# A change to a kernel

A Trainium2 kernel in Tile. Each change is traced through the code before it is run; then its result is given, and at the end why.

## The inputs

From the reference program:

~~~python
D_MODEL = 1024
BATCH = 1
SEQ = 256
DEPTH = 1
MEM_LEN = 256
SSM_WIDTH = 512
SSM_GROUP = 16
SSM_GROUPS = SSM_WIDTH // SSM_GROUP
SSM_STATE = 64
DSA_HEADS = 8
DSA_HEAD_DIM = 64
IDX_HEADS = 4
IDX_DIM = 64
IDX_TOPK_MAX = 256
Q_BLOCK = 128
MEM_HEADS = 4
MEM_HEAD_DIM = 128
N_BRANCHES = 3
ROPE_THETA = 10000.0
N_GROUPS = 4
EXPERTS_PER_GROUP = 8
N_EXPERTS = N_GROUPS * EXPERTS_PER_GROUP
TOP_K_EXPERTS = 2
EXPERT_FF = 512
EPS = 1e-6
IN_SPLITS = (SSM_WIDTH, DSA_HEADS * DSA_HEAD_DIM, DSA_HEAD_DIM, DSA_HEAD_DIM, IDX_HEADS * IDX_DIM, IDX_DIM, IDX_HEADS, MEM_HEADS * MEM_HEAD_DIM, N_BRANCHES * D_MODEL)
IN_COLS = sum(IN_SPLITS)
kernel_name = 'hybrid_s5_dsa_memxattn_hmoe'
F32 = jnp.float32
~~~

The reference program's inputs, by name, type and shape:

~~~text
x: float32 [1, 256, 1024]
mem: float32 [1, 256, 1024]
positions: int32 [1, 256]
g_mix: float32 [1, 1024]
g_mem: float32 [1, 1024]
w_in: float32 [1, 1024, 5060]
lam_re: float32 [1, 32, 64]
lam_im: float32 [1, 32, 64]
log_dt: float32 [1, 32]
b_re: float32 [1, 32, 64, 16]
b_im: float32 [1, 32, 64, 16]
c_re: float32 [1, 32, 16, 64]
c_im: float32 [1, 32, 16, 64]
d_skip: float32 [1, 512]
w_glu: float32 [1, 512, 512]
g_q: float32 [1, 64]
g_k: float32 [1, 64]
g_qm: float32 [1, 128]
g_km: float32 [1, 128]
w_mem_kv: float32 [1, 1024, 1024]
w_up_ssm: float32 [1, 512, 1024]
w_up_dsa: float32 [1, 512, 1024]
w_up_mem: float32 [1, 512, 1024]
w_out: float32 [1, 1024, 1024]
g_ffn: float32 [1, 1024]
w_group: float32 [1, 1024, 4]
b_group: float32 [1, 4]
w_expert: float32 [1, 1024, 32]
b_expert: float32 [1, 4, 8]
w_gate: float32 [1, 32, 1024, 512]
w_up: float32 [1, 32, 1024, 512]
w_down: float32 [1, 32, 512, 1024]
~~~

## The kernel

This version passes the check below. Parts that the changes do not touch are left out, as marked.

~~~python
from contextlib import ExitStack
import numpy as np
import concourse.bass as bass
import concourse.tile as tile
from concourse import mybir
from concourse._compat import with_exitstack
F32 = mybir.dt.float32
F32R = mybir.dt.float32r
BF16 = mybir.dt.bfloat16
I32 = mybir.dt.int32
I16 = mybir.dt.int16
U16 = mybir.dt.uint16
AF = mybir.ActivationFunctionType
ALU = mybir.AluOpType
AX = mybir.AxisListType
PSUM = bass.MemoryType.PSUM
D = 1024
T = 256
EPS = 1e-6
NE = 32
FF = 512
CAP = 32
TWO_PI = 6.283185307179586
PI_LO = 3.1415925
MAGIC = 12582912.0
# ... lines 26 to 28 left out
RSQRT_MAGIC = float(0x5F3759DF)
NEG = -3.0e38
MARK = -3.4e38
THR = -3.35e38
MS = 128.0 ** -0.5
SLOT = 2048
PAR = dict(ord=('qm', 'km', 'vm'), ra=1.0, rm=1.0, ring=(1, 2, 15, 23, 22), b=[2.6], pg=(3,), pm=4, ml=3, a0=8.0, s0=0.0, m0=5.0, warm=9, warm2=5, warm3=[3, 1])
NSLOT = 25
GEN = (1, 2, 3, 4, 5, 6, 10, 11, 12, 16, 18, 21)
FIXED = [s for s in range(NSLOT) if s not in GEN]
def _offsets(widths):
    off, o = {}, 0
    for k, w in widths.items():
        off[k] = (o, o + w)
        o += w
    return off, o
_EARLY = dict(halfpi=1, mask4=4, dskip=4, lre=16, lim=16, ldt=16, inv=32, iota=256, ident=128, gq=64,
              gk=64, gqm=128, gkm=128)
_LATE = dict(gffn=8, gff=8, bias=36, wr=288, tri=128, ones=128)
E_OFF, E_END = _offsets(_EARLY)
L_OFF, L_END = _offsets(_LATE)
MISC = 7 * 256 - E_END - 16
@with_exitstack
def hybrid_kernel(ctx: ExitStack, tc: tile.TileContext, A: dict, out: bass.AP, dbg=None):
    nc = tc.nc
    dbg = dbg or {}
    V, G, S, PE, SP = nc.vector, nc.gpsimd, nc.scalar, nc.tensor, nc.sync
    def dump(name, ap):
        if name in dbg:
            SP.dma_start(dbg[name], ap)
    def dump_sum(name, hi, lo):
        if name in dbg:
            t = sl(23, 0, 1024, b=4, t=T)
            V.tensor_tensor(t, hi, lo, ALU.add)
            SP.dma_start(dbg[name], t)
    pool = ctx.enter_context(tc.tile_pool(name="pool", bufs=1))
    arena = pool.tile([128, len(FIXED), SLOT], F32, name="arena")
    cur = {}
    def new(s, dt=F32):
        if s in GEN:
            cur[s] = pool.tile([128, SLOT], dt, tag=f"s{s}", name=f"s{s}")
    early = pool.tile([128, E_END], F32, name="early")
    g8 = pool.tile([128, 2, 8], F32, name="g8")
    misc = pool.tile([128, MISC], F32, name="misc")
    used = [0]
    def mi(*shape):
        n = int(np.prod(shape))
        v = misc[:, used[0]:used[0] + n]
        used[0] += n
        assert used[0] <= MISC, used[0]
        return v if len(shape) == 1 else v.rearrange("p (a b) -> p a b", a=shape[0])
    def sl(s, off, n, /, **dims):
        v = (cur[s] if s in GEN else arena[:, FIXED.index(s)])[:, off:off + n]
        if dims:
            names = list(dims)
            v = v.rearrange("p (" + " ".join(names) + ") -> p " + " ".join(names), **{k: dims[k] for k in names[:-1]})
        return v
    def ec(k):
        return early[:, E_OFF[k][0]:E_OFF[k][1]]
    ident, iota, halfpi = ec("ident"), ec("iota"), ec("halfpi")
    pp = ExitStack()
    PJ = pp.enter_context(tc.tile_pool(name="PJ", bufs=3, space=PSUM))
    MM = pp.enter_context(tc.tile_pool(name="MM", bufs=1, space=PSUM))
    AT = pp.enter_context(tc.tile_pool(name="AT", bufs=2, space=PSUM))
    SS = pp.enter_context(tc.tile_pool(name="SS", bufs=2, space=PSUM))
    def ss():
        return SS.tile([128, 512], F32, tag="ss", name="ss")
    def pj():
        return PJ.tile([128, 512], F32, tag="pj", name="pj")
    def mm():
        return MM.tile([128, 512], F32, tag="mm", name="mm")
    def at():
        return AT.tile([128, 512], F32, tag="at", name="at")
    x_tok = sl(0, 0, 2048, t=2, d=D)
    for s_ in (1, 2, 3, 4):
        new(s_, F32R)
    for s_ in (5, 6, 16, 18, 21):
        new(s_)
    hT = [sl(s, 0, 2048, k=8, t=T) for s in (1, 2)]
    mT = [sl(s, 0, 2048, k=8, t=T) for s in (3, 4)]
    xT_raw, mT_raw = sl(5, 0, 2048, k=8, t=T), sl(6, 0, 2048, k=8, t=T)
    RAW, SPL = (7, 8, 9), (10, 11, 12)
    places = {"gd": 5, "gm": 3, "gs": 4, "yd": 6, "ym": 16, "ys": 21, "ysp": 18}
    made = {}
    def gate(n):
        if "g" + n not in made:
            new(places["g" + n])
            made["g" + n] = sl(places["g" + n], 0, 2048, t=2, d=D)
        return made["g" + n]
    def pair_of(n):
        if n not in made:
            new(places[n], F32R)
            made[n] = [sl(places[n], 1024 * i, 1024, k=4, t=T) for i in range(2)]
        return made[n]
    toks = [sl(*at_, 1024, t=2, c=512) for at_ in ((0, 0), (0, 1024), (13, 1024))]
    qT, qiT = sl(14, 0, 1024, k=4, t=T), sl(14, 1024, 512, k=2, t=T)
    kbd = sl(14, 1536, 512)
    a_tok, kibd, sneg = sl(15, 0, 904, t=2, c=452), sl(15, 904, 512), sl(15, 1416, 512, t=2, s=T)
    kmT, qmT = sl(16, 0, 1024, k=4, t=T), sl(16, 1024, 1024, k=4, t=T)
    vm, uT = sl(17, 0, 1024, t=2, c=512), sl(17, 1024, 1024, k=4, t=T)
    lC, lAB = sl(18, 0, 1024).rearrange("p (g k h) -> p g k h", g=16, k=2), \
        sl(18, 1024, 1024).rearrange("p (q w s) -> p q w s", q=4, w=2)
    mem_tok = sl(5, 0, 2048, t=2, d=D)
    sms = [sl(22, 1024 * i, 1024, h=4, s=T) for i in range(2)]
    PTs = [sl(23, 1024 * i, 1024).rearrange("p (k h q) -> p k h q", k=2, h=4) for i in range(2)]
    caus, cneg = sl(24, 0, 512, t=2, s=T), sl(24, 512, 512, t=2, s=T)
    Zp = [sl(24, 1024 + 512 * i, 512).rearrange("p (g r h) -> p g r h", g=16, r=2) for i in range(2)]
    SP.dma_start(g8, A["g8"])
    SP.dma_start(xT_raw[:, 0:2], A["xT"][:, 0:2])
    warm = sl(24, 0, 512).bitcast(BF16)
    G.memset(warm, 0.0)
    S.activation(warm[:, 512:513], warm[:, 0:1], AF.Copy, scale=1.0)
    wps = at()
    for _ in range(PAR["warm"]):
        PE.matmul(wps, lhsT=warm[:, 0:128], rhs=warm[:, 0:512], start=True, stop=True)
# ... lines 144 to 146 left out
    def job(name, lhs, srcs, w, evac):
        j = dict(name=name, lhs=lhs, srcs=srcs, w=w, evac=evac, kts=4 * len(srcs), w2={}, ps=None, done=False)
        jobs.append(j)
        for i in range(2 * len(srcs)):
            if i % 2 == 0:
                halves_q.append((j, i // 2))
            quarters.append((j, i, len(halves_q) - 1))
        return j
    nload = [0]
    def load_half(n):
        while nload[0] <= n and nload[0] < len(halves_q):
            j, i = halves_q[nload[0]]
            dst = sl(RAW[nload[0] % 3], 0, 4 * j["w"], k=4, w=j["w"])
            if nload[0] == 0:
                for k in range(0, 4, 2):
                    SP.dma_start(dst[:, k:k + 2], j["srcs"][i][:, k:k + 2])
                    if k == 0:
                        SP.dma_start(xT_raw[:, 2:4], A["xT"][:, 2:4])
            else:
                SP.dma_start(dst, j["srcs"][i])
            nload[0] += 1
# ... lines 168 to 173 left out
        src = sl(RAW[hc % 3], 2 * w * (i % 2), 2 * w)
# ... lines 175 to 182 left out
        j, i, _ = quarters[q]
# ... lines 184 to 189 left out
        for k, tt in [(k, tt) for tt in range(2) for k in range(2)] if last else \
# ... lines 191 to 202 left out
    rx, rm, rxh = mi(2), mi(2), mi(2)
    def scaled(dst, r):
        def ev(tt, ps):
            S.activation(dst[:, tt, :], ps, AF.Copy, scale=r[:, tt:tt + 1])
        return ev
    def gated(n, nh):
        def ev(tt, ps):
            S.activation(gate(n)[:, tt, 512 * nh:512 * nh + 512], ps, AF.Tanh, scale=rxh[:, tt:tt + 1])
        return ev
    def halves(ap):
        return [ap[:, 0:4, :], ap[:, 4:8, :]]
    mg = sl(20, 0, 2048, t=2, d=D)
    mgT = []
    tg = sl(19, 0, 1024, t=2, c=512)
    def merge(n, nh, first):
        def ev(tt, ps):
            gt = gate(n)[:, tt, 512 * nh:512 * nh + 512]
            m = mg[:, tt, 512 * nh:512 * nh + 512]
            if first:
                V.scalar_tensor_tensor(m, gt, 1.0, ps, ALU.add, ALU.mult)
            else:
                V.scalar_tensor_tensor(gt, gt, 1.0, ps, ALU.add, ALU.mult)
                (V if n == "m" else G).tensor_tensor(m, m, gt, ALU.add)
        return ev
    def glu_ev(tt, ps):
        S.activation(tg[:, tt, :], ps, AF.Tanh, scale=0.5)
    def out_ev(nh):
        def ev(tt, ps):
            xs = x_tok[:, tt, 512 * nh:512 * nh + 512]
            V.scalar_tensor_tensor(xs, ps, 0.5, xs, ALU.mult, ALU.add)
        return ev
# ... lines 234 to 241 left out
    def gates(n, b):
        return [job("g" + n, hT, halves(A["w_g"][2 * b + nh]), 512, gated(n, nh)) for nh in range(2)]
    def ups(n, b):
        return [job(n, lambda: pair_of("y" + n), [A["w_upb"][b, nh]], 512, merge(n, nh, n == "d")) for nh in range(2)]
# ... lines 246 to 262 left out
    def load_memory():
        mem_there["done"] = True
        SP.dma_start(mT_raw, A["memT"])
        SP.dma_start(mem_tok, A["mem"].rearrange("(t p) d -> p t d", p=128))
    def split_T(dst, raw, g):
        for k in range(8):
            yield 0.4
            S.activation(dst[0][:, k], raw[:, k], AF.Copy, scale=g[:, k:k + 1])
            V.scalar_tensor_tensor(dst[1][:, k], raw[:, k], g[:, k:k + 1], dst[0][:, k], ALU.mult, ALU.subtract)
    junk = mi(64).bitcast(BF16)
    junk_x = sl(23, 1536, 512).bitcast(BF16)
    def sumsq(dst, src):
        for tt in range(2):
            S.activation(junk_x, src[:, tt, :], AF.Square, accum_out=dst[:, tt:tt + 1])
    newton = mi(3, 16)
    newton_n = [0]
    def inv_sqrt(v, n):
        w = v.shape[1]
        b = newton_n[0] % 2
        newton_n[0] += 1
        h, y, t = (newton[:, i, 8 * b:8 * b + w] for i in range(3))
        V.tensor_scalar(v, v, 1.0 / n, EPS, ALU.mult, ALU.add)
        V.tensor_scalar(y.bitcast(I32), v.bitcast(I32), -0.5, RSQRT_MAGIC, ALU.mult, ALU.add)
        V.tensor_scalar_mul(h, v, -0.5)
        for i in range(3):
            V.tensor_tensor(t, y, y, ALU.mult)
            V.tensor_tensor(t, t, h, ALU.mult)
            V.scalar_tensor_tensor(v if i == 2 else y, t, 1.5, y, ALU.add, ALU.mult)
    for n_, _ in enumerate(split_T(hT, xT_raw, g8[:, 0])):
        if n_ in (1, 3):
            split(n_ // 2)
    sumsq(rx, x_tok)
    inv_sqrt(rx, D)
    V.tensor_scalar_mul(rxh, rx, 0.5)
    def reduce_angle(a, k):
        V.tensor_scalar(k, a, 1.0 / TWO_PI, MAGIC, ALU.mult, ALU.add)
        V.tensor_scalar(k, k, MAGIC, None, ALU.subtract)
        for c in (CW1, CW2, CW3):
            V.scalar_tensor_tensor(a, k, -c, a, ALU.mult, ALU.add)
        V.tensor_scalar(a, a, PI_LO, -PI_LO, ALU.min, ALU.max)
# ... lines 303 to 314 left out
        S.activation(cth, thk, AF.Sin, scale=-1.0, bias=halfpi)
# ... lines 316 to 351 left out
    rope_t = {}
    for n_, nm in enumerate("qki"):
        rope_t[nm] = [sl(23, 768 + 256 * n_ + 128 * i, 128, t=2, c=64) for i in range(2)]
    def positions():
        V.tensor_copy(pc_f, posc)
        def parts(src, n, o):
            r = src.bitcast(U16).rearrange("p (n two) -> p n two", two=2)
            s = src.bitcast(I16).rearrange("p (n two) -> p n two", two=2)
            lo, hi = sl(13, o, n), sl(13, o + n, n)
            V.tensor_copy(lo, r[:, :, 0])
            V.tensor_copy(hi, s[:, :, 1])
            return lo, hi
        prl, prh = parts(posr, T, 0)
        pcl, pch = parts(posc, 2, 512)
        for tt in range(2):
            d1, d2 = sl(13, 1024, 256), sl(13, 1280, 256)
            G.tensor_scalar(d1, prh, pch[:, tt:tt + 1], 65536.0, ALU.subtract, ALU.mult)
            G.tensor_scalar(d2, prl, pcl[:, tt:tt + 1], None, ALU.subtract)
            G.tensor_tensor(d1, d1, d2, ALU.add)
            V.tensor_scalar(caus[:, tt, :], d1, 0.0, None, ALU.is_le)
            V.tensor_scalar(cneg[:, tt, :], caus[:, tt, :], 1.0, -NEG, ALU.subtract, ALU.mult)
        yield 2.0
        ang, angk, sin_t, cos_t = (sl(23, 64 * i, 64, t=2, c=32) for i in range(4))
        for tt in range(2):
            V.tensor_scalar_mul(ang[:, tt, :], ec("inv"), pc_f[:, tt:tt + 1])
        reduce_angle(ang, angk)
        S.activation(sin_t, ang, AF.Sin)
        S.activation(angk, ang, AF.Abs)
        S.activation(cos_t, angk, AF.Sin, scale=-1.0, bias=halfpi)
        yield 0.8
        for nm, g in (("i", None), ("k", ec("gk")), ("q", ec("gq"))):
            C, Sn = rope_t[nm]
            if g is None:
                V.tensor_copy(C[:, :, 0:32], cos_t)
                V.tensor_copy(C[:, :, 32:64], cos_t)
                V.tensor_scalar_mul(Sn[:, :, 0:32], sin_t, -1.0)
                V.tensor_copy(Sn[:, :, 32:64], sin_t)
            else:
                g1 = g[:, 0:32].unsqueeze(1).to_broadcast([128, 2, 32])
                g2 = g[:, 32:64].unsqueeze(1).to_broadcast([128, 2, 32])
                V.tensor_tensor(C[:, :, 0:32], cos_t, g1, ALU.mult)
                V.tensor_tensor(C[:, :, 32:64], cos_t, g2, ALU.mult)
                V.scalar_tensor_tensor(Sn[:, :, 0:32], sin_t, -1.0, g2, ALU.mult, ALU.mult)
                V.tensor_tensor(Sn[:, :, 32:64], sin_t, g1, ALU.mult)
        yield 1.0
    def rope(dst, src, tab, tt, nh, tmp):
        C, Sn = tab[0][:, tt, :], tab[1][:, tt, :]
        t = tmp.rearrange("p (h d) -> p h d", d=64)[:, :nh, :]
        Sb = [Sn[:, 32 * i:32 * i + 32].unsqueeze(1).to_broadcast([128, nh, 32]) for i in range(2)]
        V.tensor_tensor(t[:, :, 0:32], src[:, :, 32:64], Sb[0], ALU.mult)
        V.tensor_tensor(t[:, :, 32:64], src[:, :, 0:32], Sb[1], ALU.mult)
        V.tensor_tensor(dst, src, C.unsqueeze(1).to_broadcast([128, nh, 64]), ALU.mult)
        V.tensor_tensor(dst, dst, t, ALU.add)
    hst = mi(16)
    def head_rms(src, nh, dh, sq, st, gb=None):
        if sq is None:
            for h in range(nh):
                S.activation(junk[:, 0:dh], src[:, h, :], AF.Square, accum_out=st[:, h:h + 1])
        else:
            sq = sq.rearrange("p (h d) -> p h d", d=dh)[:, :nh, :]
            S.activation(sq, src, AF.Square)
            V.tensor_reduce(st, sq, AX.X, ALU.add)
        inv_sqrt(st, dh)
        V.tensor_tensor(src, src, st.unsqueeze(2).to_broadcast([128, nh, dh]), ALU.mult)
        if gb is not None:
            G.tensor_tensor(src, src, gb.unsqueeze(1).to_broadcast([128, nh, dh]), ALU.mult)
    def cols(tt):
        return slice(tt * 128, tt * 128 + 128)
    def transposed(src, n, ps=None):
        ps = at() if ps is None else ps
        for j in range(n):
            PE.transpose(ps[:, 128 * j:128 * j + 128], src[:, 128 * j:128 * j + 128], ident)
        return ps
# ... lines 425 to 428 left out
    def tables(hb):
        b = hbuf[hb % 2]
        m, k = b["v"]
        for j in range(2):
            g = 2 * hb + j
            G.tensor_scalar(k[:, j], iota, turn[:, g:g + 1], MAGIC, ALU.mult, ALU.add)
            G.tensor_scalar(m[:, j], iota, turn[:, g:g + 1], 0.0, ALU.mult, ALU.add)
        G.tensor_scalar(k, k, 1.0, -MAGIC, ALU.mult, ALU.add)
        G.tensor_tensor(m, m, k, ALU.subtract)
        S.activation(b["st"], m, AF.Sin, scale=6.283185)
        S.activation(b["ct"], m, AF.Abs)
        S.activation(b["ct"], b["ct"], AF.Sin, scale=-6.283185, bias=halfpi)
    def ssm():
        yield from ssm_params()
        tables(0)
        yield Ju
        for tt in range(2):
            ps = transposed(toks[0][:, tt, :], 4, ss())
            S.copy(uT[:, :, cols(tt)], ps.rearrange("p (b t) -> p b t", b=4))
        yield 0.1
        for hb in range(8):
            b = hbuf[hb % 2]
            blk, rp = hb // 2, hb % 2
            if rp == 0:
                ps = ss()
                for w in range(2):
                    PE.transpose(ps[:, 128 * w:128 * w + 128], Zp[w].rearrange("p g r h -> p (g r h)")[
                        :, 128 * blk:128 * blk + 128], ident)
                Zp_done["done"] = blk == 3
                for q in range(4):
                    S.activation(lAB[:, q].rearrange("p w s -> p (w s)"), ps[:, 0:256], AF.Copy,
                                 scale=ec("mask4")[:, q:q + 1])
                yield 0.1
            RE, IM = ss(), ss()
            for w, ps in ((0, RE), (1, IM)):
                for j in range(2):
                    PE.matmul(ps[:, 256 * j:256 * j + 256], lhsT=lAB[:, 2 * rp + j, w, :], rhs=uT[:, blk, :],
                              start=True, stop=True)
            RE, IM = (p.rearrange("p (j t) -> p j t", j=2) for p in (RE, IM))
            ct, st, v, z = b["ct"], b["st"], b["v"], b["z"]
            if hb < 7:
                tables(hb + 1)
            V.tensor_tensor(v[0], RE, ct, ALU.mult)
            V.tensor_tensor(z[0], IM, st, ALU.mult)
            G.tensor_tensor(v[0], v[0], z[0], ALU.add)
            yield 1.2
            V.tensor_tensor(v[1], IM, ct, ALU.mult)
            V.tensor_tensor(z[1], RE, st, ALU.mult)
            G.tensor_tensor(v[1], v[1], z[1], ALU.subtract)
            yield 1.2
            for w in range(2):
# ... lines 480 to 498 left out
            else:
                for o, src in ((0, yhalf), (64, yps[:, 0:T])):
                    r = slice(o, o + 64)
                    V.scalar_tensor_tensor(uT[r, blk, :], uT[r, blk, :], ec("dskip")[r, blk:blk + 1], src[r],
                                           ALU.mult, ALU.add)
                yield 0.7
        dump("yssm", uT)
        S.activation(uT, uT, AF.Gelu_apprx_tanh)
        hi, lo = pair_of("ysp")
        S.copy(hi, uT)
        V.tensor_tensor(lo, uT, hi, ALU.subtract)
        yield 1.2
        yield Jglu
        for tt in range(2):
            ps = transposed(tg[:, tt, :], 4, ss()).rearrange("p (b t) -> p b t", b=4)
            u = uT[:, :, cols(tt)]
            V.scalar_tensor_tensor(u, ps, 1.0, u, ALU.add, ALU.mult)
            hi, lo = (v[:, :, cols(tt)] for v in pair_of("ys"))
            S.activation(hi, u, AF.Copy, scale=0.5)
            V.scalar_tensor_tensor(lo, u, 0.5, hi, ALU.mult, ALU.subtract)
        dump_sum("ysT", *pair_of("ys"))
        yield 2.4
    mx, ssum = mi(16), mi(16)
    topk_done, mem_done, mem_normed, Zp_done = (dict(done=False) for _ in range(4))
    def softmax(sm, m, scale, s4):
        V.tensor_scalar_mul(m, m, -scale)
        for j in range(4):
            S.activation(sm[:, j, :], sm[:, j, :], AF.Exp, bias=m[:, j:j + 1], scale=scale, accum_out=s4[:, j:j + 1])
        V.reciprocal(s4, s4)
        for j in range(4):
            (G if j in PAR['pg'] else V).tensor_scalar_mul(sm[:, j, :], sm[:, j, :], s4[:, j:j + 1])
    def p_transposed(sm, PT, new_ps):
        for kt in range(2):
            ps = new_ps()
            for j in range(4):
                PE.transpose(ps[:, 128 * j:128 * j + 128], sm[:, j, kt * 128:kt * 128 + 128], ident)
            S.copy(PT[:, kt], ps.rearrange("p (b t) -> p b t", b=4))
    def y_split(n, h, c, ps):
        hi, lo = (v[:, h, c] for v in pair_of("y" + n))
        S.copy(hi, ps)
        V.tensor_tensor(lo, ps, hi, ALU.subtract)
    def attention():
        yield from positions()
        G.memset(kbd, 0.0)
        G.memset(kibd, 0.0)
        yield Ja
        for tt in range(2):
            c = cols(tt)
            qk = sl(22, 512 * tt, 512, h=8, d=64)
            tmp = sl(22, 1024, 512)
            rope(qk[:, 0:5, :], a_tok[:, tt, 128:448].rearrange("p (h d) -> p h d", h=5), rope_t["i"], tt, 5, tmp)
            G.tensor_copy(qk[:, 5, :], qk[:, 4, :])
            yield 1.6
            ksrc = a_tok[:, tt, 0:64].rearrange("p (h d) -> p h d", h=1)
            head_rms(ksrc, 1, 64, sl(22, 1536, 64), hst[:, 8 * tt:8 * tt + 1])
            rope(qk[:, 6:7, :], ksrc, rope_t["k"], tt, 1, tmp)
            G.tensor_copy(qk[:, 7, :], qk[:, 6, :])
            yield 1.0
            ps = transposed(sl(22, 512 * tt, 512), 4)
            V.tensor_copy(qiT[:, :, c], ps[:, 0:256].rearrange("p (b t) -> p b t", b=2))
            for o in range(2):
                h = slice(64 * o, 64 * o + 64)
                S.copy(kibd[h, 256 * o + 128 * tt:256 * o + 128 * tt + 128], ps[h, 256:384])
                S.copy(kbd[h, 256 * o + 128 * tt:256 * o + 128 * tt + 128], ps[h, 384:512])
            yield 0.4
        iscs = []
        for tt in range(2):
            r = sms[tt]
            for hp in range(2):
                ps = at()
                PE.matmul(ps, lhsT=qiT[:, hp, cols(tt)], rhs=kibd, start=True, stop=True)
                S.activation(r[:, 2 * hp:2 * hp + 2, :].rearrange("p h s -> p (h s)"), ps, AF.Relu)
            wi = hst[:, 8 * tt:8 * tt + 4]
            V.tensor_scalar_mul(wi, a_tok[:, tt, 448:452], 0.0625)
            isc = sl(13, 256 * tt, 256)
            V.tensor_scalar_mul(isc, r[:, 0, :], wi[:, 0:1])
# ... lines 575 to 581 left out
        for tt in range(2):
# ... lines 583 to 587 left out
            V.scalar_tensor_tensor(isc, isc, THR, caus[:, tt, :], ALU.is_le, ALU.mult)
            V.tensor_scalar(sneg[:, tt, :], isc, 1.0, -NEG, ALU.subtract, ALU.mult)
            yield 0.5
        dump("sneg", sneg)
        topk_done["done"] = True
        yield Jq
        for tt in range(2):
            src = toks[1][:, tt, :].rearrange("p (h d) -> p h d", h=8)
            head_rms(src, 8, 64, sl(22, 512 * tt, 512), hst[:, 8 * tt:8 * tt + 8])
            yield 1.5
            qr = sl(22, 512 * tt, 512, h=8, d=64)
            rope(qr, src, rope_t["q"], tt, 8, sl(22, 1024 + 512 * tt, 512))
            yield 1.9
            ps = transposed(sl(22, 512 * tt, 512), 4)
            S.copy(qT[:, :, cols(tt)], ps.rearrange("p (b t) -> p b t", b=4))
            yield 0.1
        dump("qT", qT)
        v_tok = a_tok[:, :, 64:128]
        def scores(tt, h4):
            sm, m = sms[h4], mx[:, 8 + 4 * h4:12 + 4 * h4]
            for i in range(2):
                ps = at()
                PE.matmul(ps, lhsT=qT[:, 2 * h4 + i, cols(tt)], rhs=kbd, start=True, stop=True)
                for o in range(2):
                    V.tensor_tensor_reduce(sm[:, 2 * i + o, :], ps[:, 256 * o:256 * o + 256], sneg[:, tt, :], 1.0,
                                           MARK, ALU.add, ALU.max, m[:, 2 * i + o:2 * i + o + 1])
                yield 0.7
            softmax(sm, m, 0.125, ssum[:, 8 * tt + 4 * h4:8 * tt + 4 * h4 + 4])
            yield 1.2
        def values(tt, h4):
            PT = PTs[h4]
            p_transposed(sms[h4], PT, at)
            yield 0.1
            ps = at().rearrange("p (h t) -> p h t", h=4)[:, 0:2]
            for i in range(2):
                for o in range(2):
                    for kt in range(2):
                        PE.matmul(ps[64 * o:64 * o + 64, i, :], lhsT=v_tok[:, kt, :], rhs=PT[:, kt, 2 * i + o, :],
                                  start=kt == 0, stop=kt == 1)
            yield mem_done
            y_split("d", slice(2 * h4, 2 * h4 + 2), cols(tt), ps)
            yield 0.4
        its = [(tt, h4) for tt in range(2) for h4 in range(2)]
        yield from scores(*its[0])
        for n in range(4):
            if n < 3:
                yield from scores(*its[n + 1])
            yield from values(*its[n])
        dump_sum("ydT", *pair_of("yd"))
    hst_m, mx_m, ss_m = mi(16), mi(8), mi(8)
    def memory():
        sumsq(rm, mem_tok)
        inv_sqrt(rm, D)
        yield from split_T(mT, mT_raw, g8[:, 1])
        for J, tok, dst, g in ((Jkm, toks[0], kmT, "gkm"), (Jqm, toks[2], qmT, "gqm")):
            yield J
            for tt in range(2):
                head_rms(tok[:, tt, :].rearrange("p (h d) -> p h d", h=4), 4, 128, None, hst_m[:, 8 * tt:8 * tt + 4], ec(g))
                yield 1.0
                ps = transposed(tok[:, tt, :], 4, mm())
                S.copy(dst[:, :, cols(tt)], ps.rearrange("p (b t) -> p b t", b=4))
                yield 0.1
        mem_normed["done"] = True
        yield Jvm
        PT = sl(6, 0, 2048).rearrange("p (k h q) -> p k h q", k=2, h=4)
        for tt in range(2):
            sm, m = sl(5, 1024 * tt, 1024, h=4, s=T), mx_m[:, 4 * tt:4 * tt + 4]
            for h2 in range(2):
                ps = mm()
                for i in range(2):
                    PE.matmul(ps[:, 256 * i:256 * i + 256], lhsT=qmT[:, 2 * h2 + i, cols(tt)], rhs=kmT[:, 2 * h2 + i, :],
                              start=True, stop=True)
                pv = ps.rearrange("p (h s) -> p h s", h=2)
                V.tensor_reduce(m[:, 2 * h2:2 * h2 + 2], pv, AX.X, ALU.max)
                S.copy(sm[:, 2 * h2:2 * h2 + 2, :], pv)
                yield 0.6
            softmax(sm, m, MS, ss_m[:, 4 * tt:4 * tt + 4])
            yield 1.2
            p_transposed(sm, PT[:, :, :, cols(tt)], mm)
            yield 0.1
        for h2 in range(2):
            ps = mm().rearrange("p (h t) -> p h t", h=2)
            for i in range(2):
                h = 2 * h2 + i
                for kt in range(2):
                    PE.matmul(ps[:, i, :], lhsT=vm[:, kt, 128 * h:128 * h + 128], rhs=PT[:, kt, h, :], start=kt == 0,
                              stop=kt == 1)
            y_split("m", slice(2 * h2, 2 * h2 + 2), slice(0, T), ps)
            yield 0.6
        dump_sum("ymT", *pair_of("ym"))
        mem_done["done"] = True
    def merged_T(nh):
        if not mgT:
            for s_ in (5, 6):
                new(s_, F32R)
                mgT.append(sl(s_, 0, 2048, k=8, t=T))
        for tt in range(2):
            ps = transposed(mg[:, tt, 512 * nh:512 * nh + 512], 4, ss()).rearrange("p (b t) -> p b t", b=4)
            o = [mgT[n][:, 4 * nh:4 * nh + 4, cols(tt)] for n in range(2)]
            S.copy(o[0], ps)
            V.tensor_tensor(o[1], ps, o[0], ALU.subtract)
    gens = [[attention(), PAR['a0'], None, PAR['ra']], [ssm(), PAR['s0'], None, 1.0], [memory(), PAR['m0'], mem_there, PAR['rm']]]
    def advance(budget):
# ... lines 691 to 706 left out
    def drain(gen_done):
        while any(g[0] is gen_done for g in gens):
            n = len(gens)
            advance(0.1)
            if len(gens) == n and all(g[2] is not None and not g[2]["done"] for g in gens):
                return
    nq = len(quarters)
    RING = (13, 24) + PAR['ring'] + (18, 19, 21, 4, 3, RAW[nq // 2 % 3], 20, RAW[(nq // 2 + 1) % 3],
            RAW[(nq // 2 + 2) % 3]) + tuple(SPL[(nq + i) % 3] for i in range(3)) + (5, 6, 16)
    def chunks(src, by_columns=False):
        g, u = (src(n).rearrange("(p k) f -> p k f", k=8) for n in ("w_gate", "w_up"))
        d = src("w_down").rearrange("(h b p) d -> p h b d", h=2, b=2)
        dc = src("w_down").rearrange("(f p) d -> p f d", p=128)
        return [v[:, 4 * i:4 * i + 4, :] for i in range(2) for v in (g, u)] + \
            ([dc[:, :, 512 * i:512 * i + 512] for i in range(2)] if by_columns else [d[:, i] for i in range(2)])
# ... lines 722 to 724 left out
    def place(n):
        s = RING[n % len(RING)]
        new(s)
        chunk_at[n] = sl(s, 0, SLOT)
        return chunk_at[n]
    def feed(upto):
        while fed[0] < min(upto, len(allc)):
            c = allc[fed[0]]
            dst = place(fed[0]).rearrange("p (k w) -> p k w", k=c.shape[1])
            SP.dma_start(dst, c)
            fed[0] += 1
    late = sl(14, 0, L_END)
    def lc(k):
        return late[:, L_OFF[k][0]:L_OFF[k][1]]
    att, stt, mmt = (g[0] for g in gens)
    x_back = [False]
    def finish(gen):
        while True:
            g = next((g for g in gens if g[0] is gen), None)
            if g is None or (g[2] is not None and not g[2]["done"]):
                return
            try:
                r = next(gen)
            except StopIteration:
                gens.remove(g)
                return
            g[2] = r if isinstance(r, dict) else None
    x2T = []
    def x2_T(nh):
        if not x2T:
            new(16)
            x2T.append(sl(16, 0, 2048, k=8, t=T))
        for tt in range(2):
            ps = transposed(x_tok[:, tt, 512 * nh:512 * nh + 512], 4, at()).rearrange("p (b t) -> p b t", b=4)
            (S.copy if tt else V.tensor_copy)(x2T[0][:, 4 * nh:4 * nh + 4, cols(tt)], ps)
    ssq4 = mi(4)
    def x2_half(nh):
        x2_T(nh)
        for tt in range(2):
            S.activation(sl(17, 0, 512), x_tok[:, tt, 512 * nh:512 * nh + 512], AF.Square,
                         accum_out=ssq4[:, 2 * nh + tt:2 * nh + tt + 1])
    def logits(nh):
        for tt in range(2):
            for kt in range(4 * nh, 4 * nh + 4):
                PE.matmul(lps[tt], lhsT=x2T[0][:, kt, cols(tt)], rhs=wr[:, kt, :], start=kt == 0, stop=kt == 7)
    wr = lc("wr").rearrange("p (k w) -> p k w", k=8)
    tri, ones = (lc(n_).bitcast(BF16)[:, 0:128] for n_ in ("tri", "ones"))
    def router_loads():
        SP.dma_start(x_tok, A["x"].rearrange("(t p) d -> p t d", p=128))
        SP.dma_start(late, A["late"])
        for n_, v in (("tri", tri), ("ones", ones)):
            t_ = sl(14, 1216, 128)
            G.tensor_copy(t_, lc(n_))
            G.tensor_copy(v, t_)
        G.tensor_tensor(wr, wr, lc("gffn").unsqueeze(2).to_broadcast([128, 8, 36]), ALU.mult)
    for q in range(len(quarters)):
        j, i, _ = quarters[q]
        if j is Jkm and i == 0:
            finish(mmt)
# ... lines 784 to 799 left out
        if j is Jo[1] and i == 1:
            x2_half(0)
        if j is Jo[1] and i == 2:
            lps = [ss()[:, 0:36] for _ in range(2)]
            logits(0)
            S.activation(newton[:, 0, 0:1], ssq4[:, 1:2], AF.Sqrt)
        if mem_normed["done"] and topk_done["done"]:
            free.add(13)
        if Zp_done["done"] and topk_done["done"]:
            free.add(24)
        if all(g[0] is not att for g in gens):
            if 15 not in free:
                router_loads()
            free.update((15, 22, 23))
        if all(g[0] is not stt for g in gens):
            free.update((18, 19))
# ... lines 816 to 822 left out
        for before, n in ((7, 13), (5, 15), (3, 17), (2, 18), (1, 19)):
# ... lines 824 to 828 left out
    def rt(*shape):
        n = 2 * int(np.prod(shape, initial=1))
        v = sl(14, rto[0], n)
        rto[0] += n
        assert rto[0] <= 1152
        if not shape:
            return v
        names = ["t", "a", "b"][:1 + len(shape)]
        return v.rearrange("p (" + " ".join(names) + ") -> p " + " ".join(names), t=2,
                           **({"a": shape[0]} if len(shape) > 1 else {}))
# ... lines 839 to 848 left out
    for tt in range(2):
        V.scalar_tensor_tensor(lgp[:, tt, 0:4], lps[tt][:, 0:4], r2[:, tt:tt + 1], lc("bias")[:, 0:4], ALU.mult, ALU.add)
        V.scalar_tensor_tensor(elr[:, tt], lps[tt][:, 4:36], r2[:, tt:tt + 1], lc("bias")[:, 4:36], ALU.mult, ALU.add)
    def b_(t, n):
        return t.unsqueeze(2).to_broadcast([128, t.shape[1], n])
    wps = at()
    for _ in range(PAR["warm2"]):
# ... lines 856 to 860 left out
    for tt in range(2):
        V.match_replace(out=mk[:, tt, :], in_to_replace=lst[:, tt, :], in_values=lgp[:, tt, :], imm_value=MARK)
    V.tensor_scalar(pen, mk[:, :, 0:4], THR, -1.0e30, ALU.is_gt, ALU.mult)
    V.tensor_tensor(el, el, pen.unsqueeze(3).to_broadcast([128, 2, 4, 8]), ALU.add)
    for tt in range(2):
        V.max(out=top[:, tt, :], in_=elr[:, tt, :])
    V.tensor_copy(lst2[:, :, 0:2], top[:, :, 0:2])
    for tt in range(2):
        V.match_replace(out=mke[:, tt, :], in_to_replace=lst2[:, tt, :], in_values=elr[:, tt, :], imm_value=MARK)
# ... lines 870 to 892 left out
    both = sl(14, 1184, 16).bitcast(BF16)
    V.tensor_tensor(both, asg[:, 0, :], asg[:, 1, :], ALU.add)
    cps = at()[0:1, 0:32]
    PE.matmul(cps, lhsT=ones[:, 0:1], rhs=both, start=True, stop=True)
# ... lines 897 to 903 left out
    ACC = ctx.enter_context(tc.tile_pool(name="ACC", bufs=1, space=PSUM))
    W4 = ctx.enter_context(tc.tile_pool(name="W4", bufs=4, space=PSUM))
    acc = [[ACC.tile([128, 512], F32, tag=f"acc{tt}{nh}", name=f"acc{tt}{nh}") for nh in range(2)] for tt in range(2)]
    gff = mi(8)
    V.tensor_copy(gff, lc("gff"))
    def w4():
        return W4.tile([128, 512], F32, tag="w4", name="w4")
# ... lines 911 to 913 left out
    SH = [yhalf, early[:, E_OFF["gq"][0]:E_OFF["gq"][0] + 256]]
    def one_hot(dst, col, fac):
        for tt in range(2):
            G.tensor_scalar(dst[:, tt, :], iota[:, 0:CAP], col[:, tt:tt + 1], fac[:, tt:tt + 1], ALU.is_equal, ALU.mult)
    def turned(n):
        ps = w4()[:, 0:256].rearrange("p (t q) -> p t q", t=2)
        for tt in range(2):
            PE.transpose(ps[:, tt, :], Cf[:, tt, :], ident)
        CT = sl(14, 256 * n, 256, t=2, q=128)
        V.tensor_copy(CT, ps)
        return CT
    def combine(CT, y, n, nh, start=False, stop=False):
        for tt in range(2):
            PE.matmul(acc[tt][nh], lhsT=CT[0:n, tt, :], rhs=y[0:n], start=start, stop=stop)
    def group(n, e0, weights, done, first=False, last=False, extra=False):
        b = n % 2
        wts = {}
        def weights_of(j):
            if j not in wts:
                wts[j] = weights(j)
            return wts[j]
        def dispatch(half):
            xg = w4().rearrange("p (k s) -> p k s", k=4)
            for k in range(4):
                for tt in range(2):
                    PE.matmul(xg[:, k, :], lhsT=x_tok[:, tt, 4 * half + k::8], rhs=Df[:, tt, :], start=tt == 0,
                              stop=tt == 1)
            for k in range(0, 4, 2):
                h = slice(4 * half + k, 4 * half + k + 2)
                V.tensor_tensor(xe[:, h], xg[:, k:k + 2], b_(gff[:, h], 128), ALU.mult)
        def gate_up(j, gu, half):
            wt = weights_of(j)
            for kt in range(4 * half, 4 * half + 4):
                for q in range(4):
                    w = wt[2 * (kt // 4) + q // 2].rearrange("p (k w) -> p k w", k=4)
                    PE.matmul(gu[32 * q:32 * q + 32, :], lhsT=xe[:, kt, 32 * j:32 * j + 32],
                              rhs=w[:, kt % 4, 256 * (q % 2):256 * (q % 2) + 256], start=kt == 0, stop=kt == 7,
                              tile_position=(0, 32 * q))
            done(j, 2 * half + 2)
# ... lines 953 to 964 left out
        CT = turned(b)
        if last:
            V.tensor_copy(Cm[:, :, 0:3], Cm[:, :, 3:4].to_broadcast([128, 2, 3, CAP]))
            CTL = turned(1 - b)
# ... lines 969 to 1030 left out
        for nh in range(2):
# ... lines 1032 to 1038 left out
    def late_weights(e0, j):
        ws = []
        for i, c in enumerate(chunks(lambda n: A[n][bass.ds(e0 + j, 1)].rearrange("o a b -> (o a) b"))):
            s_ = SPARE[i]
            new(s_)
            ws.append(sl(s_, 0, SLOT))
            SP.dma_start(ws[-1].rearrange("p (k w) -> p k w", k=c.shape[1]), c)
        return ws
    for g in range(8):
        if g == 7:
            SPARE = [RING[n % len(RING)] for n in range(len(allc) - len(RING), len(allc) - len(RING) + 7)]
# ... lines 1050 to 1067 left out
    def rows8(m):
        return np.ascontiguousarray(m.reshape(128, 8, -1))
    def tiles(m):
        return np.ascontiguousarray(m.reshape(-1, 128, m.shape[1]).transpose(1, 0, 2))
    def rep(v):
        return np.broadcast_to(v.reshape(1, -1), (128, v.size))
    def pairs(m):
        m = m.reshape(16, 2, *m.shape[1:])
        return np.moveaxis(m, 0, 2).reshape(128, 16, *m.shape[3:])
# ... lines 1077 to 1087 left out
        "wr": tiles(np.concatenate([i["w_group"][0], i["w_expert"][0]], 1)).reshape(128, -1),
# ... lines 1089 to 1109 left out
def kernel(**inputs):
    import concourse.bacc as bacc
    from concourse.bass_utils import run_bass_kernel_spmd
    arrays = layout(**inputs)
    nc = bacc.Bacc("TRN2", target_bir_lowering=False, num_devices=1)
    aps = {n: nc.dram_tensor(n, a.shape, mybir.dt.from_np(a.dtype), kind="ExternalInput").ap()
           for n, a in arrays.items()}
    out = nc.dram_tensor("out_0_dram", (T, D), F32, kind="ExternalOutput").ap()
    with tile.TileContext(nc, schedule_with_timeline_sim=True) as tc:
        hybrid_kernel(tc, aps, out)
    r = run_bass_kernel_spmd(nc, [arrays], core_ids=[0])
    return np.asarray(r.results[0]["out_0_dram"]).reshape(1, T, D)
~~~

## The check

Each version is built for the chip and then run in the instruction-level simulator with its race detector on. The run must end, and the outputs must be finite and agree with the reference within bounds. A version can fail by a data race, a semaphore race, a deadlock, NaN or inf, wrong values, a read of memory that it has not written, or a refusal by the build. The simulator fills memory that was never written with NaN and refuses most reads of bytes that still belong to an earlier tile. Tile gives a tile its slot at its first write; tiles of one tag take their slots in the order in which the code first writes them, while other ready work may be reordered; a deadlock over slots is found when the kernel is built. The race detector takes semaphore waits and drains, with what follows from them, as order. Queue order serves between TensorE's matmuls and transposes, except in the row-tile case below; on another engine it does not order a compute instruction's write after an earlier compute instruction's read, whatever the distance. It also counts as data races, when nothing orders them, two engines on one PSUM bank and 32-partition quadrant, reads included; two matmuls from different row tiles of one tiling mode into one bank and quadrant; and two Pool instructions in which different Q7 cores both read or both write the same 16 partitions, the cores being counted from each operand's start partition. A wait on an engine's compute instruction covers its earlier compute instructions. Most reads of SBUF or PSUM bytes last written under another tensor's name are refused, padding included.

## Change 1, to the kernel above

~~~diff
--- before.py
+++ after.py
@@ -34,7 +34,7 @@
 SLOT = 2048
 PAR = dict(ord=('qm', 'km', 'vm'), ra=1.0, rm=1.0, ring=(1, 2, 15, 23, 22), b=[2.6], pg=(3,), pm=4, ml=3, a0=8.0, s0=0.0, m0=5.0, warm=9, warm2=5, warm3=[3, 1])
 NSLOT = 25
-GEN = (1, 2, 3, 4, 5, 6, 10, 11, 12, 16, 18, 21)
+GEN = (1, 2, 3, 4, 5, 6, 10, 11, 12, 14, 16, 18, 21)
 FIXED = [s for s in range(NSLOT) if s not in GEN]
 def _offsets(widths):
     off, o = {}, 0
@@ -90,9 +90,9 @@
     PJ = pp.enter_context(tc.tile_pool(name="PJ", bufs=3, space=PSUM))
     MM = pp.enter_context(tc.tile_pool(name="MM", bufs=1, space=PSUM))
     AT = pp.enter_context(tc.tile_pool(name="AT", bufs=2, space=PSUM))
-    SS = pp.enter_context(tc.tile_pool(name="SS", bufs=2, space=PSUM))
-    def ss():
-        return SS.tile([128, 512], F32, tag="ss", name="ss")
+    SS = pp.enter_context(tc.tile_pool(name="SS", bufs=1, space=PSUM))
+    def ss(n=1):
+        return SS.tile([128, 1024], F32, tag="ss", name="ss")[:, 0:512 * n]
     def pj():
         return PJ.tile([128, 512], F32, tag="pj", name="pj")
     def mm():
@@ -100,7 +100,7 @@
     def at():
         return AT.tile([128, 512], F32, tag="at", name="at")
     x_tok = sl(0, 0, 2048, t=2, d=D)
-    for s_ in (1, 2, 3, 4):
+    for s_ in (1, 2, 3, 4, 14):
         new(s_, F32R)
     for s_ in (5, 6, 16, 18, 21):
         new(s_)
@@ -121,13 +121,14 @@
             made[n] = [sl(places[n], 1024 * i, 1024, k=4, t=T) for i in range(2)]
         return made[n]
     toks = [sl(*at_, 1024, t=2, c=512) for at_ in ((0, 0), (0, 1024), (13, 1024))]
-    qT, qiT = sl(14, 0, 1024, k=4, t=T), sl(14, 1024, 512, k=2, t=T)
-    kbd = sl(14, 1536, 512)
-    a_tok, kibd, sneg = sl(15, 0, 904, t=2, c=452), sl(15, 904, 512), sl(15, 1416, 512, t=2, s=T)
+    qi2, q2 = sl(14, 0, 1024, h=4, t=T), sl(14, 0, 1024, h=8, t=128)
+    kk = sl(14, 1024, 1024).rearrange("p (w n t) -> p w n t", w=2, n=2)
+    a_tok, sneg = sl(15, 0, 904, t=2, c=452), sl(15, 1416, 512, t=2, s=T)
+    qr = [sl(22, 0, 512), sl(15, 904, 512)]
     kmT, qmT = sl(16, 0, 1024, k=4, t=T), sl(16, 1024, 1024, k=4, t=T)
     vm, uT = sl(17, 0, 1024, t=2, c=512), sl(17, 1024, 1024, k=4, t=T)
     lC, lAB = sl(18, 0, 1024).rearrange("p (g k h) -> p g k h", g=16, k=2), \
-        sl(18, 1024, 1024).rearrange("p (q w s) -> p q w s", q=4, w=2)
+        sl(18, 1024, 256, w=2, s=128)
     mem_tok = sl(5, 0, 2048, t=2, d=D)
     sms = [sl(22, 1024 * i, 1024, h=4, s=T) for i in range(2)]
     PTs = [sl(23, 1024 * i, 1024).rearrange("p (k h q) -> p k h q", k=2, h=4) for i in range(2)]
@@ -274,13 +275,13 @@
     def sumsq(dst, src):
         for tt in range(2):
             S.activation(junk_x, src[:, tt, :], AF.Square, accum_out=dst[:, tt:tt + 1])
-    newton = mi(3, 16)
+    newton = mi(3, 32)
     newton_n = [0]
     def inv_sqrt(v, n):
         w = v.shape[1]
         b = newton_n[0] % 2
         newton_n[0] += 1
-        h, y, t = (newton[:, i, 8 * b:8 * b + w] for i in range(3))
+        h, y, t = (newton[:, i, 16 * b:16 * b + w] for i in range(3))
         V.tensor_scalar(v, v, 1.0 / n, EPS, ALU.mult, ALU.add)
         V.tensor_scalar(y.bitcast(I32), v.bitcast(I32), -0.5, RSQRT_MAGIC, ALU.mult, ALU.add)
         V.tensor_scalar_mul(h, v, -0.5)
@@ -443,7 +444,7 @@
         tables(0)
         yield Ju
         for tt in range(2):
-            ps = transposed(toks[0][:, tt, :], 4, ss())
+            ps = transposed(toks[0][:, tt, :], 4)
             S.copy(uT[:, :, cols(tt)], ps.rearrange("p (b t) -> p b t", b=4))
         yield 0.1
         for hb in range(8):
@@ -455,16 +456,15 @@
                     PE.transpose(ps[:, 128 * w:128 * w + 128], Zp[w].rearrange("p g r h -> p (g r h)")[
                         :, 128 * blk:128 * blk + 128], ident)
                 Zp_done["done"] = blk == 3
-                for q in range(4):
-                    S.activation(lAB[:, q].rearrange("p w s -> p (w s)"), ps[:, 0:256], AF.Copy,
-                                 scale=ec("mask4")[:, q:q + 1])
+                S.copy(lAB.rearrange("p w s -> p (w s)"), ps[:, 0:256])
                 yield 0.1
-            RE, IM = ss(), ss()
-            for w, ps in ((0, RE), (1, IM)):
+            ri = ss(2).rearrange("p (j w t) -> p j w t", j=2, w=2)
+            for w in range(2):
                 for j in range(2):
-                    PE.matmul(ps[:, 256 * j:256 * j + 256], lhsT=lAB[:, 2 * rp + j, w, :], rhs=uT[:, blk, :],
-                              start=True, stop=True)
-            RE, IM = (p.rearrange("p (j t) -> p j t", j=2) for p in (RE, IM))
+                    o = 64 * rp + 32 * j
+                    PE.matmul(ri[:, j, w], lhsT=lAB[o:o + 32, w, :], rhs=uT[o:o + 32, blk, :], start=True, stop=True,
+                              tile_position=(o, 0))
+            RE, IM = ri[:, :, 0], ri[:, :, 1]
             ct, st, v, z = b["ct"], b["st"], b["v"], b["z"]
             if hb < 7:
                 tables(hb + 1)
@@ -510,7 +510,7 @@
         yield 1.2
         yield Jglu
         for tt in range(2):
-            ps = transposed(tg[:, tt, :], 4, ss()).rearrange("p (b t) -> p b t", b=4)
+            ps = transposed(tg[:, tt, :], 4).rearrange("p (b t) -> p b t", b=4)
             u = uT[:, :, cols(tt)]
             V.scalar_tensor_tensor(u, ps, 1.0, u, ALU.add, ALU.mult)
             hi, lo = (v[:, :, cols(tt)] for v in pair_of("ys"))
@@ -537,11 +537,21 @@
         hi, lo = (v[:, h, c] for v in pair_of("y" + n))
         S.copy(hi, ps)
         V.tensor_tensor(lo, ps, hi, ALU.subtract)
+    def parts_of(dst, ps):
+        ps = ps.rearrange("p (b t) -> p b t", t=128)
+        for o in range(2):
+            r, r_ = (slice(64 * n, 64 * n + 64) for n in (o, 1 - o))
+            S.copy(dst[r, o::2], ps[r])
+            V.tensor_tensor(dst[r_, o::2], ps[r], dst[r, o::2], ALU.subtract)
+    def products_of(ps, q, w):
+        for i in range(2):
+            for n in range(2):
+                PE.matmul(ps[:, 256 * i:256 * i + 256], lhsT=q[:, i, :], rhs=kk[:, w, n, :], start=n == 0, stop=n == 1)
     def attention():
         yield from positions()
-        G.memset(kbd, 0.0)
-        G.memset(kibd, 0.0)
         yield Ja
+        head_rms(a_tok[:, :, 0:64], 2, 64, sl(22, 1536, 128), hst[:, 0:2])
+        yield 1.5
         for tt in range(2):
             c = cols(tt)
             qk = sl(22, 512 * tt, 512, h=8, d=64)
@@ -549,24 +559,20 @@
             rope(qk[:, 0:5, :], a_tok[:, tt, 128:448].rearrange("p (h d) -> p h d", h=5), rope_t["i"], tt, 5, tmp)
             G.tensor_copy(qk[:, 5, :], qk[:, 4, :])
             yield 1.6
-            ksrc = a_tok[:, tt, 0:64].rearrange("p (h d) -> p h d", h=1)
-            head_rms(ksrc, 1, 64, sl(22, 1536, 64), hst[:, 8 * tt:8 * tt + 1])
-            rope(qk[:, 6:7, :], ksrc, rope_t["k"], tt, 1, tmp)
+            rope(qk[:, 6:7, :], a_tok[:, tt, 0:64].rearrange("p (h d) -> p h d", h=1), rope_t["k"], tt, 1, tmp)
             G.tensor_copy(qk[:, 7, :], qk[:, 6, :])
             yield 1.0
             ps = transposed(sl(22, 512 * tt, 512), 4)
-            V.tensor_copy(qiT[:, :, c], ps[:, 0:256].rearrange("p (b t) -> p b t", b=2))
-            for o in range(2):
-                h = slice(64 * o, 64 * o + 64)
-                S.copy(kibd[h, 256 * o + 128 * tt:256 * o + 128 * tt + 128], ps[h, 256:384])
-                S.copy(kbd[h, 256 * o + 128 * tt:256 * o + 128 * tt + 128], ps[h, 384:512])
+            parts_of(qi2[:, :, c], ps[:, 0:256])
+            S.copy(kk[:, :, 0, c], ps[:, 256:512].rearrange("p (w t) -> p w t", w=2))
+            V.tensor_tensor(kk[:, :, 1, c], ps[:, 256:512].rearrange("p (w t) -> p w t", w=2), kk[:, :, 0, c], ALU.subtract)
             yield 0.4
         iscs = []
         for tt in range(2):
             r = sms[tt]
             for hp in range(2):
                 ps = at()
-                PE.matmul(ps, lhsT=qiT[:, hp, cols(tt)], rhs=kibd, start=True, stop=True)
+                products_of(ps, qi2[:, 2 * hp:2 * hp + 2, cols(tt)], 0)
                 S.activation(r[:, 2 * hp:2 * hp + 2, :].rearrange("p h s -> p (h s)"), ps, AF.Relu)
             wi = hst[:, 8 * tt:8 * tt + 4]
             V.tensor_scalar_mul(wi, a_tok[:, tt, 448:452], 0.0625)
@@ -591,23 +597,23 @@
         dump("sneg", sneg)
         topk_done["done"] = True
         yield Jq
+        head_rms(toks[1].rearrange("p t (h d) -> p (t h) d", h=8), 16, 64, sl(22, 0, 1024), hst)
+        yield 3.0
         for tt in range(2):
             src = toks[1][:, tt, :].rearrange("p (h d) -> p h d", h=8)
-            head_rms(src, 8, 64, sl(22, 512 * tt, 512), hst[:, 8 * tt:8 * tt + 8])
-            yield 1.5
-            qr = sl(22, 512 * tt, 512, h=8, d=64)
-            rope(qr, src, rope_t["q"], tt, 8, sl(22, 1024 + 512 * tt, 512))
+            rope(qr[tt].rearrange("p (h d) -> p h d", h=8), src, rope_t["q"], tt, 8, sl(22, 1024 + 512 * tt, 512))
             yield 1.9
-            ps = transposed(sl(22, 512 * tt, 512), 4)
-            S.copy(qT[:, :, cols(tt)], ps.rearrange("p (b t) -> p b t", b=4))
+        def queries(tt):
+            ps = transposed(qr[tt], 4)
             yield 0.1
-        dump("qT", qT)
+            parts_of(q2, ps)
+            yield 1.4
         v_tok = a_tok[:, :, 64:128]
         def scores(tt, h4):
             sm, m = sms[h4], mx[:, 8 + 4 * h4:12 + 4 * h4]
             for i in range(2):
                 ps = at()
-                PE.matmul(ps, lhsT=qT[:, 2 * h4 + i, cols(tt)], rhs=kbd, start=True, stop=True)
+                products_of(ps, q2[:, 4 * h4 + 2 * i:4 * h4 + 2 * i + 2, :], 1)
                 for o in range(2):
                     V.tensor_tensor_reduce(sm[:, 2 * i + o, :], ps[:, 256 * o:256 * o + 256], sneg[:, tt, :], 1.0,
                                            MARK, ALU.add, ALU.max, m[:, 2 * i + o:2 * i + o + 1])
@@ -628,22 +634,25 @@
             y_split("d", slice(2 * h4, 2 * h4 + 2), cols(tt), ps)
             yield 0.4
         its = [(tt, h4) for tt in range(2) for h4 in range(2)]
+        yield from queries(0)
         yield from scores(*its[0])
         for n in range(4):
+            if n == 1:
+                yield from queries(1)
             if n < 3:
                 yield from scores(*its[n + 1])
             yield from values(*its[n])
         dump_sum("ydT", *pair_of("yd"))
-    hst_m, mx_m, ss_m = mi(16), mi(8), mi(8)
+    hst_m, mx_m, ss_m = mi(8), mi(8), mi(8)
     def memory():
         sumsq(rm, mem_tok)
         inv_sqrt(rm, D)
         yield from split_T(mT, mT_raw, g8[:, 1])
         for J, tok, dst, g in ((Jkm, toks[0], kmT, "gkm"), (Jqm, toks[2], qmT, "gqm")):
             yield J
+            head_rms(tok.rearrange("p t (h d) -> p (t h) d", h=4), 8, 128, None, hst_m, ec(g))
+            yield 1.8
             for tt in range(2):
-                head_rms(tok[:, tt, :].rearrange("p (h d) -> p h d", h=4), 4, 128, None, hst_m[:, 8 * tt:8 * tt + 4], ec(g))
-                yield 1.0
                 ps = transposed(tok[:, tt, :], 4, mm())
                 S.copy(dst[:, :, cols(tt)], ps.rearrange("p (b t) -> p b t", b=4))
                 yield 0.1
@@ -682,7 +691,7 @@
                 new(s_, F32R)
                 mgT.append(sl(s_, 0, 2048, k=8, t=T))
         for tt in range(2):
-            ps = transposed(mg[:, tt, 512 * nh:512 * nh + 512], 4, ss()).rearrange("p (b t) -> p b t", b=4)
+            ps = transposed(mg[:, tt, 512 * nh:512 * nh + 512], 4).rearrange("p (b t) -> p b t", b=4)
             o = [mgT[n][:, 4 * nh:4 * nh + 4, cols(tt)] for n in range(2)]
             S.copy(o[0], ps)
             V.tensor_tensor(o[1], ps, o[0], ALU.subtract)
@@ -733,9 +742,8 @@
             dst = place(fed[0]).rearrange("p (k w) -> p k w", k=c.shape[1])
             SP.dma_start(dst, c)
             fed[0] += 1
-    late = sl(14, 0, L_END)
     def lc(k):
-        return late[:, L_OFF[k][0]:L_OFF[k][1]]
+        return sl(14, 0, L_END)[:, L_OFF[k][0]:L_OFF[k][1]]
     att, stt, mmt = (g[0] for g in gens)
     x_back = [False]
     def finish(gen):
@@ -767,16 +775,18 @@
         for tt in range(2):
             for kt in range(4 * nh, 4 * nh + 4):
                 PE.matmul(lps[tt], lhsT=x2T[0][:, kt, cols(tt)], rhs=wr[:, kt, :], start=kt == 0, stop=kt == 7)
-    wr = lc("wr").rearrange("p (k w) -> p k w", k=8)
-    tri, ones = (lc(n_).bitcast(BF16)[:, 0:128] for n_ in ("tri", "ones"))
     def router_loads():
         SP.dma_start(x_tok, A["x"].rearrange("(t p) d -> p t d", p=128))
-        SP.dma_start(late, A["late"])
+        new(14)
+        SP.dma_start(sl(14, 0, L_END), A["late"])
+        wr = lc("wr").rearrange("p (k w) -> p k w", k=8)
+        tri, ones = (lc(n_).bitcast(BF16)[:, 0:128] for n_ in ("tri", "ones"))
         for n_, v in (("tri", tri), ("ones", ones)):
             t_ = sl(14, 1216, 128)
             G.tensor_copy(t_, lc(n_))
             G.tensor_copy(v, t_)
         G.tensor_tensor(wr, wr, lc("gffn").unsqueeze(2).to_broadcast([128, 8, 36]), ALU.mult)
+        return wr, tri, ones
     for q in range(len(quarters)):
         j, i, _ = quarters[q]
         if j is Jkm and i == 0:
@@ -800,7 +810,7 @@
         if j is Jo[1] and i == 1:
             x2_half(0)
         if j is Jo[1] and i == 2:
-            lps = [ss()[:, 0:36] for _ in range(2)]
+            lps = [v[:, 0:36] for v in (ss(), mm())]
             logits(0)
             S.activation(newton[:, 0, 0:1], ssq4[:, 1:2], AF.Sqrt)
         if mem_normed["done"] and topk_done["done"]:
@@ -809,7 +819,7 @@
             free.add(24)
         if all(g[0] is not att for g in gens):
             if 15 not in free:
-                router_loads()
+                wr, tri, ones = router_loads()
             free.update((15, 22, 23))
         if all(g[0] is not stt for g in gens):
             free.update((18, 19))
~~~

### Trace

1. The hunks, in order.
- `GEN` gains 14: slot 14 leaves `arena` and becomes tag `s14`, first tile F32R.
- `SS` becomes one tile of [128, 1024] fp32, two banks, `bufs=1`.
- Slot 14 now holds `qi2`, `q2` (both 0:1024) and `kk` (1024:2048); `qr` is new; `lAB` shrinks to 256 columns.
- `newton` grows to 3 × 32.
- Three `transposed` calls move from `ss()` to `at()`.
- SSM: one copy into `lAB`, row-tiled K=32 matmuls into `ri`.
- New `parts_of` and `products_of`; two memsets removed; `head_rms` calls batched.
- `queries(tt)` fills `q2` per token tile.
- `hst_m` shrinks to 8.
- `late`, `wr`, `tri`, `ones` move into `router_loads` after `new(14)`.
- `lps` takes `ss()` and `mm()`.

2. Space. PSUM: PJ 3 + MM 1 + AT 2 + SS 2 = 8 banks, all there are. SBUF: `arena` loses 8 KiB and `s14` adds 8 KiB. `misc` gains 48 columns for `newton` and loses 8 for `hst_m`; some `mi` calls are left out, so the total against `MISC` cannot be formed.

3. SSM matmuls. `o = 64 * rp + 32 * j` gives 0 and 32 for hb = 0, 64 and 96 for hb = 1 and hb = 7. Both operands start at partition o, matching `tile_position=(o, 0)`. Do two row tiles share a bank? `ri[:, j, w]` starts at column 512j + 256w, so j = 0 stays in the first bank and j = 1 in the second. From hb = 0 to hb = 1, row tiles 0 and 64 write the same bank, but the second belongs to a new tile of the single slot, which waits for the four VectorE readers of the first, and these waited for its matmuls. No slot cycle arises: the rp = 0 tile `ps = ss()` is read only by the `lAB` copy, traced before `ss(2)`. Lines 480 to 498, which define `yps`, are left out.

4. Values of `lAB`. The old code scaled all rows by `mask4[:, q]` and contracted over 128; the new code contracts over rows 32q to 32q+31 with q = 2rp + j. These agree if `mask4` selects 32-row blocks; its contents are in the omitted `layout`.

5. `parts_of`, dtypes. `dst` is a view of the F32R tile `s14`. `split_T` and `y_split` write an F32R high part with `S.copy` or an activation and form the remainder on VectorE; the new lines use those operand kinds. One input is PSUM, one is SBUF, so the limit of one PSUM tensor input holds.

6. `parts_of`, partitions. For o = 0: r = 0:64, r_ = 64:128. `S.copy(dst[r, o::2], ps[r])` writes the even heads' high part on partitions 0 to 63. Then `V.tensor_tensor(dst[r_, o::2], ps[r], dst[r, o::2], ALU.subtract)` reads partitions 0 to 63 of both inputs and writes 64 to 127. For o = 1 it reads 64 to 127 and writes 0 to 63. Is the shifted output legal? The Trainium skill, in "VectorE: DVE Perf Modes", gives its hang and refusal rules for two SBUF inputs that start apart; here the inputs start together and only one is in SBUF, and its model tracks the output's start quadrant separately. Whether the builder accepts the shift is not settled by the printed lines; it remains a risk.

7. `parts_of`, a bank race? ScalarE's copy for o = 1 reads quadrants 2 and 3 while VectorE's subtract for o = 0 reads quadrants 0 and 1: different quadrants. The later `S.copy(kk[:, :, 0, c], ps[:, 256:512]...)` reads all quadrants of the bank that VectorE reads, with no data dependence on the subtracts. Tile serializes any same-bank pair of two engines within one tile, which supplies the order.

8. Products. For block b, partitions 0:64 of `ps` hold head 2b and 64:128 head 2b+1; `dst[., o::2]` index b is head 2b + o. Each head column then holds high on one half and low on the other. `qk[:, 5]` and `qk[:, 7]` copy heads 4 and 6, so `kk[:, w]` has the key on both halves; w = 0 is the indexer key (columns 256:384), w = 1 the attention key. The contraction over 128 gives (high + low) · k_n, summed over n = 0, 1. In the bank, group i = 0 finishes before group i = 1 starts. By the Trainium skill's "PSUM — Partial Sum Buffer", the second start clears bits and leaves data, and matmuls complete in program order, so columns 0:256 survive. The output layout (head i at 256i) matches what `Relu` and `tensor_tensor_reduce` read.

9. Removed memsets. `kbd` and `kibd` needed zeros; `kk` is written whole: both w, both n, 128 columns per tt. `qi2` is complete after tt = 1, before the indexer matmuls. The bytes 904:1416 of slot 15 are now first written by `rope` into `qr[1]`.

10. Lifetimes of `qr` and `q2`. `head_rms` squares into 22[0:1024], then `qr[0]` overwrites 22[0:512] after the reduce. `queries(0)` reads `qr[0]` before `scores(0, 0)` writes `sms[0]` there. `qr[1]` lies in slot 15 between `a_tok` (0:904) and `sneg` (1416:1928), untouched by `sms`. The order is queries(0), scores(0,0), scores(0,1), values(0,0), queries(1), scores(1,0): `q2` is overwritten only after both tt = 0 score passes are traced, and Tile orders that write after their reads.

11. Batched `head_rms`. Widths are 2, 16 and 8; `newton[:, i, 16 * b:16 * b + w]` ends at 32 at most. `toks[1]` as (t h) d is 16 × 64 = 1024, `sq` 1024, `hst` 16 wide. Memory: 8 × 128 with `hst_m` of 8. `hst[:, 0:2]` is consumed before `wi` reuses it. The evacuation calls are in the omitted `product`.

12. `at()` with more users, two slots. `values` holds one tile across `yield mem_done`, and `queries` one across `yield 0.1`. The SSM's new uses and `merged_T` trace their readers with no yield in between, so one slot keeps turning. The reader `y_split("d")` waits for slot 6, freed by `memory`, which takes its PSUM from `mm()`. Interleaving comes from `advance`, left out; a slot cycle through queue order is not excluded, only not visible.

13. `router_loads`. `new(14)` runs once attention has left `gens`, so every reader of the F32R tile is traced. The new tile is F32: the DMA does not cast, and covers 0:L_END (8+8+36+288+128+128 = 596). `t_` at 1216 is written before it is read. `lc` resolves `cur[14]` at call time. `wr` is bound in the enclosing scope before `logits(0)`, provided attention ends before `Jo[1]`, which depends on `yd`. The `rt` buffers and `both` now start on bytes that still belong to the earlier F32R tile; `both` is written first, lines 839 to 848 are left out.

14. `lps`. One tile from SS and one from MM, separate banks, each with its own start at kt = 0. `merged_T` and `x2_T` use `at()`, so no printed line asks for either single slot while `lps` is open.

15. Weighing. No fault is certain on the printed lines. The possible ones, in order met: a refusal at the build (the partition-shifted subtract, the `MISC` assert, F32R operands), a slot cycle over `ss` or `at` through omitted lines, a read of unwritten slot 14. The riskiest new access is the row-tiled matmul, closed by the `(j w t)` layout of `ri`, which gives each row tile its own bank. The forecast is a pass.

Verdict before the run: it passes the check (chance of passing: 62 in 100).

### Result

The version passed the check.

## Why change 1 passed

A near version failed with a data race:

~~~text
PsumBankConflict: PSUM bank conflict (core 0): PE WRITE(ss_299) and the earlier PE WRITE(ss_299) both use PSUM bank 7, partitions 0-31, and nothing orders them: the earlier instruction is PE instruction #103 and engine PE is only synchronized with PE instructions through #102. PSUM collision: two Tensor Engine matmuls from different row tiles (stationary operands at SBUF partitions 0 and 32, tiling mode 32x128) write the same PSUM bank quadrant (partitions 0-127 and 0-127) without ordering. The PE array runs different row tiles of one tiling mode concurrently; on trn2 this is NRT error 1004 (PSUM_COLLISION) at 4 or more fp32 columns per matmul and silently wrong sums at 1-2 columns.
[cut]
~~~

From that version to this one (the hunks that bear on the fault; 4 others are left out):

~~~diff
--- before.py
+++ after.py
@@ -91,7 +91,7 @@
     MM = pp.enter_context(tc.tile_pool(name="MM", bufs=1, space=PSUM))
     AT = pp.enter_context(tc.tile_pool(name="AT", bufs=2, space=PSUM))
-    SS = pp.enter_context(tc.tile_pool(name="SS", bufs=2, space=PSUM))
-    def ss():
-        return SS.tile([128, 512], F32, tag="ss", name="ss")
+    SS = pp.enter_context(tc.tile_pool(name="SS", bufs=1, space=PSUM))
+    def ss(n=1):
+        return SS.tile([128, 1024], F32, tag="ss", name="ss")[:, 0:512 * n]
     def pj():
         return PJ.tile([128, 512], F32, tag="pj", name="pj")
@@ -459,11 +459,11 @@
                 S.copy(lAB.rearrange("p w s -> p (w s)"), ps[:, 0:256])
                 yield 0.1
-            RE, IM = ss(), ss()
-            for i in range(2):
-                for w, ps in ((0, RE), (1, IM)):
-                    o = 64 * rp + 32 * (i ^ w)
-                    PE.matmul(ps[:, 256 * (i ^ w):256 * (i ^ w) + 256], lhsT=lAB[o:o + 32, w, :], rhs=uT[o:o + 32, blk, :],
-                              start=True, stop=True, tile_position=(o, 0))
-            RE, IM = (p.rearrange("p (j t) -> p j t", j=2) for p in (RE, IM))
+            ri = ss(2).rearrange("p (j w t) -> p j w t", j=2, w=2)
+            for w in range(2):
+                for j in range(2):
+                    o = 64 * rp + 32 * j
+                    PE.matmul(ri[:, j, w], lhsT=lAB[o:o + 32, w, :], rhs=uT[o:o + 32, blk, :], start=True, stop=True,
+                              tile_position=(o, 0))
+            RE, IM = ri[:, :, 0], ri[:, :, 1]
             ct, st, v, z = b["ct"], b["st"], b["v"], b["z"]
             if hb < 7:
~~~

The exposed place is the four K=32 matmuls with `tile_position=(o, 0)`. The rule comes from the message, and the Trainium skill's "PSUM — Partial Sum Buffer" agrees with it: matmuls from different row tiles of one tiling mode may not write one bank and quadrant unordered, and queue order does not serve between them.

In the near version, `RE, IM = ss(), ss()` gave one bank per `w`, with `o = 64 * rp + 32 * (i ^ w)`. For rp = 0, `RE` received row tile 0 and then 32, and `IM` received 32 and then 0. The columns were disjoint, but each output covers all 128 partitions of the same bank. That matches the message: bank 7, stationary operands at partitions 0 and 32. The pair is likely the first and third matmul, both into `RE`. At 256 columns the message implies error 1004 on trn2 (not run).

The passing version allocates `[128, 1024]` fp32, two banks, and `"p (j w t) -> p j w t"` starts `ri[:, j, w]` at column 512j + 256w. Each bank thus sees one `o` per trip. With `bufs=1`, the next tile waits for the VectorE readers of `RE` and `IM`.

The original kernel also put two matmuls in one bank, but they contracted over all 128 rows without row tiles, so queue order held.

The trace in hindsight. Step 3 decided it: it asked whether two row tiles share a bank and closed the question with the offset 512j + 256w, the point on which the near version failed.

Steps 2 (`MISC` total), 3 (`yps`), 4 (`mask4`), 11 (evacuation calls), 12 (`advance`) and 13 (`rt` buffers) rested partly on left-out lines and said so. The result settles their doubts for the build and the simulator: `misc` fits, no slot cycle forms, no unwritten part of slot 14 is read, and the values agree. It also shows that the builder accepts the F32R operands and the partition-shifted subtract of step 6; their behaviour on a chip is not run.

To carry over. When a change turns full-height matmuls into row-tiled ones, list the row offset and the PSUM bank of every matmul in a trip, and check that no bank and quadrant receives two row offsets of one tiling mode without a wait or an explicit drain between them. Disjoint columns and interleaved issue order do not separate them.
